# A change to a kernel

A Trainium2 kernel in Tile. Each change is traced through the code before it is run; then its result is given, and at the end why.

## The inputs

From the reference program:

~~~python
D_MODEL = 1024
BATCH = 1
SEQ = 512
DEPTH = 2
DEC_BATCH = 1
DEC_SEQ = 64
PAST_LEN = 512
CHUNK = 64
N_A_LAYERS = DEPTH // 2
N_B_LAYERS = DEPTH - N_A_LAYERS
CONV_WIDTH = 31
CONV_STATE = CONV_WIDTH - 1
N_HEADS = 16
HEAD_DIM = D_MODEL // N_HEADS
N_KV_HEADS = 4
GROUP = N_HEADS // N_KV_HEADS
D_FF = -(-8 * D_MODEL // (3 * 256)) * 256
Q_BLOCK = 128
EPS = 1e-6
kernel_name = "yoco_conformer_conv_stick_breaking_stream_step"
_drawn_inputs = setup_inputs
def setup_inputs(seed: int = 0) -> dict:
    key = jax.random.key(seed)
    ks = jax.random.split(key, 24)
    f32 = jnp.float32
    D, HD, KVD = D_MODEL, N_HEADS * HEAD_DIM, N_KV_HEADS * HEAD_DIM
    def nrm(k, shape, scale):
        return jax.random.normal(k, shape, f32) * scale
    def gain(k, shape):
        return 1.0 + 0.05 * jax.random.normal(k, shape, f32)
    return {
        "x_prompt": nrm(ks[0], (BATCH, SEQ, D), 1.0),
        "x_sample": nrm(ks[1], (DEC_BATCH, DEC_SEQ, D), 1.0),
        "state_conv": nrm(ks[2], (N_A_LAYERS, DEC_BATCH, CONV_STATE, D), 0.5),
        "cache_k": nrm(ks[3], (DEC_BATCH, PAST_LEN, N_KV_HEADS, HEAD_DIM), 1.0),
        "cache_v": nrm(ks[4], (DEC_BATCH, PAST_LEN, N_KV_HEADS, HEAD_DIM), 1.0),
        "a_norm_g": gain(ks[5], (N_A_LAYERS, D)),
        "conv_w_in": nrm(ks[6], (N_A_LAYERS, D, 2 * D), D ** -0.5),
        "conv_b_in": nrm(ks[7], (N_A_LAYERS, 2 * D), 0.02),
        "conv_w_dw": nrm(ks[8], (N_A_LAYERS, CONV_WIDTH, D), CONV_WIDTH ** -0.5),
        "conv_b_dw": nrm(ks[9], (N_A_LAYERS, D), 0.02),
        "conv_ln_g": gain(ks[10], (N_A_LAYERS, D)),
        "conv_ln_b": nrm(ks[11], (N_A_LAYERS, D), 0.02),
        "conv_w_out": nrm(ks[12], (N_A_LAYERS, D, D), D ** -0.5),
        "conv_b_out": nrm(ks[13], (N_A_LAYERS, D), 0.02),
        "kv_norm_g": gain(ks[14], (D,)),
        "w_kv": nrm(ks[15], (D, 2 * KVD), D ** -0.5),
        "b_norm_g": gain(ks[16], (N_B_LAYERS, D)),
        "w_q": nrm(ks[17], (N_B_LAYERS, D, HD), D ** -0.5),
        "w_o": nrm(ks[18], (N_B_LAYERS, HD, D), HD ** -0.5),
        "ffn_norm_g": gain(ks[19], (DEPTH, D)),
        "ffn_w_gu": nrm(ks[20], (DEPTH, D, 2 * D_FF), D ** -0.5),
        "ffn_w_down": nrm(ks[21], (DEPTH, D_FF, D), D_FF ** -0.5),
        "final_norm_g": gain(ks[22], (D,)),
    }
def setup_inputs(seed=0):
    import zlib
    import numpy as np
    out = dict(_drawn_inputs(seed))
    spreads = {}
    factors = {'conv_ln_b': 4.063, 'b_norm_g': 5.208}
    for name, (base, spread) in spreads.items():
        noise = np.random.default_rng([zlib.crc32(name.encode()), seed]).standard_normal(out[name].shape)
        drawn = base * np.exp(spread * noise) if base else spread * noise
        out[name] = __import__('jax').numpy.asarray(drawn.astype(out[name].dtype))
    for name, factor in factors.items():
        out[name] = (out[name] * factor).astype(out[name].dtype)
    return out
~~~

## The kernel

This version passes the check below. Parts that the changes do not touch are left out, as marked.

~~~python
import concourse.bass as bass
from concourse import mybir
F32 = mybir.dt.float32
F32R = mybir.dt.float32r
BF16 = mybir.dt.bfloat16
AF = mybir.ActivationFunctionType
ALU = mybir.AluOpType
E = mybir.EngineType
P = 128
D = 1024
NC = D // P
SEQ = 512
DEC = 64
T = SEQ + DEC
HA = T // 2
W = 31
# ... lines 17 to 24 left out
YW = UW - CS
# ... lines 26 to 33 left out
N_PE = (4, 6, 6, 8, 13, 12, 15, 16)
# ... lines 35 to 57 left out
ORDER = (0, 4, 1, 5, 2, 6, 3, 7)
DK = ((0, 6), (6, 14), (14, 22))
PAIRS = ((0, 4), (1, 5), (2, 6), (3, 7))
# ... lines 61 to 64 left out
FIRST = ((("b0", "b1"), ("b4", "b5")), (("b4", "b5"), ("b0", "b1")))
FIRST_ALONE = (("b2", "b3", "b0"), ("b2", "b3", "b4"))
# ... lines 67 to 74 left out
class Plan:
# ... lines 76 to 82 left out
        self.port = 0.0
    def op(self, eng, cost, fn, reads=(), writes=(), lat=0.0, group=None, bias=0.0, urgent=False, port=False):
        i, deps = len(self.ops), set()
        for k in reads:
            if k in self.w:
                deps.add(self.w[k])
            self.r.setdefault(k, []).append(i)
        for k in writes:
            deps.update(self.r.pop(k, ()))
            if k in self.w:
                deps.add(self.w[k])
            self.w[k] = i
        deps.discard(i)
        self.ops.append((eng, cost, fn, deps, lat, group, bias, urgent, port or eng == "Pool"))
        self.end.append(0.0)
    def edge(self, d, i):
        a, b = self.ops[d], self.ops[i]
        return a[4] + (self.SAME.get(a[0], 0.0) if a[0] == b[0] else max(0.2 if a[0] == "PE" else 0.0, self.TO.get(b[0], 0.2)))
    def order(self):
# ... lines 102 to 104 left out
        for i in range(n0, n):
# ... lines 106 to 108 left out
            for d in new:
                succ[d].append(i)
# ... lines 111 to 121 left out
        for i in range(n0, n):
            if not left[i]:
                ready.setdefault(self.ops[i][0], []).append(i)
        for _ in range(n - n0):
            best = None
            for e, lst in ready.items():
                if lst:
                    t = max(self.free.get(e, 0.0), min(avail[i] for i in lst))
# ... lines 130 to 146 left out
            for j in succ[i]:
                avail[j] = max(avail[j], self.end[i] + self.edge(i, j))
                left[j] -= 1
                if not left[j]:
                    ready.setdefault(self.ops[j][0], []).append(j)
# ... lines 152 to 158 left out
def build(tc, xT, vec, st, ck, cv, w_in, w_out, gu, down, wk, wv, wq, wo, yT, csp, css, kp, ks, vp, vs):
    nc = tc.nc
    from contextlib import ExitStack
    ctx = ExitStack()
    base = ctx.enter_context(tc.tile_pool(name="base", bufs=1))
    wpool = ctx.enter_context(tc.tile_pool(name="wpool", bufs=1))
    xpool = ctx.enter_context(tc.tile_pool(name="xpool", bufs=1))
    kpool = ctx.enter_context(tc.tile_pool(name="kpool", bufs=1))
    psum = []
    def psum_pool(name):
        if psum:
            psum.pop().close()
        psum.append(ExitStack())
        return psum[0].enter_context(tc.tile_pool(name=name, bufs=1, space=bass.MemoryType.PSUM, reuse_waits="tile"))
    pp = psum_pool("pp0")
    srcs, units, tile_units, jobs = [], [], {}, []
    def src(ap, n):
        srcs.append((ap, n))
        return len(srcs) - 1
    def direct(ap, n):
        i = src(ap, n)
        tile_units[i] = []
        for a in range(0, n, 512):
            tile_units[i].append(len(units))
            units.append(("raw", i, a, min(n - a, 512)))
    def fast(pairs, k, order=FAST):
        w, first = k * P, len(jobs)
        lo = [src(p[0], 2 * w) for p in pairs]
        up = [src(p[1], 2 * w) for p in pairs]
        jobs.extend((i0, i1, k, {}) for i0, i1 in zip(lo, up))
        for m in order:
            for j in range(first, len(jobs)):
                i0, i1, _, us = jobs[j]
                us[m] = len(units)
                units.append({1: ("raw", i0, 0, w), 2: ("raw", i0, w, w), 4: ("raw", i1, w, w)}.get(m, ("sum", j, m, w)))
    def ffn_srcs(l):
        direct(gu[l, 0], 1024)
        direct(gu[l, NF], 1024)
# ... lines 197 to 203 stand in the diff
                if last:
                    for m in PAIRS[3]:
                        direct(down[l, m][:, a * P : b * P], (b - a) * P)
    ends = []
    for c in range(NC):
        for o in (NC, 0):
            direct(w_in[c + o], 1024)
    ends.append((len(srcs), len(units)))
    for m in ORDER:
        direct(w_out[m], 1024)
    ffn_srcs(0)
    ends.append((len(srcs), len(units)))
    for t in range(2):
        direct(wk[t], 1024)
    for t in range(2):
        direct(wv[t], 1024)
    for m in range(NC):
        direct(wq[m], 1024)
    for m in range(NC):
        direct(wo[0, m], 512)
    ends.append((len(srcs), len(units)))
    for m in ORDER:
        direct(wo[1, m], 512)
    ffn_srcs(1)
    ends.append((len(srcs), len(units)))
    h_all = base.tile([P, NC, T], F32, name="h")
    h = [h_all[:, c, :] for c in range(NC)]
    X = {}
    def load_raw(i, tag):
        ap, n = srcs[i]
        X[("raw", i)] = t = wide(tag).tile([P, 1024], F32, name=f"wr{i}", tag=tag)
        nc.sync.dma_start(t[:, :n], ap)
    def wide(tag):
        return wpool if tag in WPOOL else cur[0]
    vecs = base.tile([P, NV], F32, name="vecs")
    nc.sync.dma_start(vecs[:, :V_DW], vec[:, :V_DW])
    first = wpool.tile([P, 1024], F32, name="wr0", tag="wr0")
# ... lines 241 to 265 left out
        X[key] = (pool or cur[0]).tile(list(shape), dt, name="_".join(map(str, key)), tag=tag)
        return X[key]
    cur = [base]
    def act(n, scaled=True):
        return 0.186 + n * 0.000834 if scaled else 0.16 + n * 0.000715
    def dve(n, ptr=False):
        return n / 960 + (0.13 if ptr else 0.07)
# ... lines 273 to 278 left out
    def newps(key, tag):
        if isinstance(tag, tuple):
            def f():
                X[key] = [tile(key + (q,), t, (P, 512), pool=pp) for q, t in enumerate(tag)]
            op("PE", 0.0, f, writes=list(tag))
        else:
            op("PE", 0.0, lambda: tile(key, tag, (P, 1024), pool=pp), writes=both(tag))
    def table(name, reads=()):
# ... lines 287 to 293 left out
    for u, (kind, i, _, _) in enumerate(units):
# ... lines 295 to 301 left out
    def advance():
# ... lines 303 to 311 left out
        while pos["unit"] < len(units):
# ... lines 313 to 322 left out
            for q in list(raw_at):
                if last_use[q] == u:
                    free["wr"].append(raw_at.pop(q))
# ... lines 326 to 328 left out
    def sum_op(j, m, tag, x, y, sub=True):
        n = jobs[j][2] * P
        def f(e):
            t = tile(("S", j, m), tag, (P, 512))
            eng(e).tensor_tensor(t[:, :n], x[1](), y[1](), op=ALU.subtract if sub else ALU.add)
# ... lines 334 to 352 left out
    def sum_after(j, m):
        i0, _, k, _ = jobs[j]
        n = k * P
        if m == 6:
            t = X[("St", j, 6)]
            def f(e):
                X[("S", j, 3)] = v = X[("S", j, 6)]
                eng(e).tensor_tensor(v[:, :n], X[("raw", i0)][:, n : 2 * n], v[:, :n], op=ALU.subtract)
            op(S_ENG[3], cst(S_ENG[3], n), lambda: f(S_ENG[3]), reads=[raw_at[i0]], writes=[t], port=True)
        else:
            free["S"].append(X[("St", j, m)])
    def split_unit(u, tag):
# ... lines 365 to 367 left out
        if kind == "sum":
# ... lines 369 to 371 left out
            def get():
                return X[("S", i, a)][:, :n]
        else:
            st = (raw_at[i], int(a > 0))
            le = lo_eng[0]
            def get():
# ... lines 378 to 383 left out
        def hi():
            if not bank:
                place()
            nc.scalar.activation(X[("w", u)][0][:, :n], get(), AF.Copy)
        def hi_bank():
            place()
            t = tile(("hp", u), bank, (P, 512), F32R, pool=pp)
            nc.scalar.activation(t[:, :n], get(), AF.Copy)
        def lo():
            a, b = X[("hp", u) if bank else ("w", u)], X[("w", u)][1]
            a = a if bank else a[0]
            eng(le).tensor_tensor(b[:, :n], get(), a.bitcast(F32)[:, :n], op=ALU.subtract)
        if bank:
            le = "DVE"
            op("ACT", act(n, False), hi_bank, reads=[st], writes=[bank, th, tl])
            op("ACT", act(n, False), hi, reads=[st], writes=[th])
            op(le, cst(le, n), lo, reads=[st, bank], writes=[tl])
        else:
            op("ACT", act(n, False), hi, reads=[st], writes=[th, tl])
            op(le, cst(le, n), lo, reads=[st, th], writes=[tl], port=True)
# ... lines 404 to 407 left out
    def drop(*us):
        for u in us:
            free["w"].append(unit_at[u])
        advance()
    def take():
        while pos["tile"] not in tile_units:
            pos["tile"] += 1
        pos["tile"] += 1
        return pos["tile"] - 1
# ... lines 417 to 421 left out
    def by_part(tag):
        return [(tag, 0), (tag, 1)]
# ... lines 424 to 429 left out
    def by_half(x):
        return [tuple(t[:, a : a + w] for t in x) for (a, w) in HALVES]
# ... lines 432 to 437 left out
    def mm_ops(dst, tag, wi, xkeys, start=True, stop=True, halves=(0, 1), xdeps=None, order=None, keep=False):
        n = len(xkeys)
        for q, k in enumerate(order or range(n)):
            xk, u = xkeys[k], tile_units[wi][k // 4]
            def f(k=k, xk=xk, u=u, q=q):
                hi, lo = X[("w", u)]
                o = full(X[dst])
                s = slice(k % 4 * P, (k % 4 + 1) * P)
                for j in range(3):
                    for hf in halves:
                        v = X[xk][hf]
                        xh, xl = v() if callable(v) else v
                        nc.tensor.matmul(
                            o[hf], (hi, hi, lo)[j][:, s], (xh, xl, xh)[j],
                            start=(start and q == 0 and j == 0), stop=(stop and q == n - 1 and j == 2),
                        )
            deps = xdeps(xk) if xdeps else [xk + ("h",), xk + ("l",)]
            if isinstance(tag, tuple):
                out = [tag[hf] for hf in halves]
            else:
                out = [tag] if len(halves) == 2 else [(tag, halves[0])]
            op("PE", 3 * len(halves) * pe(HA), f, reads=wkeys(u) + deps, writes=out, group=None if wi < 2 * NC else (wi, halves))
        if not keep:
            drop(*tile_units[wi])
# ... lines 462 to 526 left out
    def sums_op(key, tag, parts, halves=(0, 1), segs=None, bias=99.0):
        for j, (t, dep) in enumerate(parts):
            def f(j=j, t=t):
                for hf in halves:
                    o = full(X[key])[hf]
                    for i, (q, a, n) in enumerate(segs[hf] if segs else ((0,) + HALVES[hf],)):
# ... lines 533 to 537 left out
    def split_x(c, g):
        def hi():
            a, b = (xpool.tile([P, T], F32R, name=f"x{p}{c}_{g}", tag=f"x{p}{c}") for p in "hl")
            X[("xt", c)] = (a, b)
            X[("x", c)] = by_half((a, b))
            nc.scalar.activation(a, h[c], AF.Copy, scale=col(g + c))
        def lo():
            a, b = X[("xt", c)]
            nc.vector.scalar_tensor_tensor(b, h[c], col(g + c), a.bitcast(F32), op0=ALU.mult, op1=ALU.subtract)
        op("ACT", act(T), hi, reads=H(c) + ["vecs"], writes=[("x", c, "h")] + by_part(f"xh{c}") + by_part(f"xl{c}"))
        op("DVE", dve(T, True), lo, reads=H(c) + [("x", c, "h")], writes=[("x", c, "l")], port=True)
    xkeys = [("x", c) for c in range(NC)]
    def add_h(m, key, tag, bias=None):
        def f():
            for p, (a, n) in zip(full(X[key]), HALVES):
                hs = h[m][:, a : a + n]
                if bias is None:
                    nc.vector.tensor_tensor(hs, p, hs, op=ALU.add)
                else:
                    nc.vector.scalar_tensor_tensor(hs, p, col(bias), hs, op0=ALU.add, op1=ALU.add)
        op("DVE", dve(T, bias is not None) + 0.07, f, reads=tags(tag), writes=H(m))
    conv_pool = ExitStack()
    cp = conv_pool.enter_context(tc.tile_pool(name="conv", bufs=1, reuse_waits="tile"))
# ... lines 561 to 565 left out
    prs = [0]
# ... lines 567 to 570 left out
    def warm(n):
        newps(("warm",), "p2")
# ... lines 573 to 579 left out
    for c in range(NC):
        sqx.append(cp.tile([P, YW], F32, name=f"sqx{c}", tag=f"y{c}")[:, :T])
# ... lines 582 to 590 left out
    wi = take()
    newps(("pg", 0), "p0")
    mm_ops(("pg", 0), "p0", wi, xkeys)
    newps(("cs",), "p3")
# ... lines 595 to 597 left out
        op(e, cst(e, T), f, reads=[("y", b)], writes=[("y", a)], port=True)
# ... lines 599 to 602 left out
    op("ACT", 0.36, lambda: nc.scalar.activation(dw2[:, :, 0], vecs[:, V_DW:NV], AF.Copy), reads=["vecdw"], writes=["dwh"])
    op("DVE", 0.33, lambda: nc.vector.tensor_tensor(dw2[:, :, 1], vecs[:, V_DW:NV], dwf[:, :, 0], op=ALU.subtract), reads=["dwh"], writes=["dwl"], port=True)
    def taps(c):
        ts = [t for t in range(W) if t % 2 or t // 2 >= N_PE[c]]
        return ts[: len(ts) - N_POOL[c]], ts[len(ts) - N_POOL[c] :]
# ... lines 608 to 638 left out
    def conv(c):
# ... lines 640 to 643 left out
        def hi():
            nc.scalar.activation(tile(("uh", c), "uh", (P, UW), F32R), X[("u", c)], AF.Copy)
        def lo():
            nc.vector.tensor_tensor(tile(("ul", c), "ul", (P, UW), F32R), X[("u", c)], X[("uh", c)].bitcast(F32), op=ALU.subtract)
        op("ACT", act(UW, False), hi, reads=[ut], writes=["uh"])
        op("DVE", dve(UW), lo, reads=[ut, "uh"], writes=["ul"], port=True)
        n = N_PE[c]
        for i in range(n):
            k = c * W + 2 * i
            def f(i=i, k=k):
                d = tile(("dg", c, i), f"dg{i}", (P, 2, P), F32R)
                for j in range(2):
                    nc.scalar.activation(d[:, j, :], ident, AF.Copy, scale=dwf[:, k, j : j + 1])
# ... lines 657 to 665 left out
        newps(("py", c), yt)
        for i in range(n):
            def f(i=i):
                d, uh, ul = X[("dg", c, i)], X[("uh", c)], X[("ul", c)]
                for j, (a, b) in enumerate(((0, uh), (0, ul), (1, uh))):
# ... lines 671 to 676 left out
        for i, t in enumerate(dts):
# ... lines 678 to 685 left out
        for i, t in enumerate(pts):
            m = prs[0] % N_PR
            prs[0] += bool(i)
            def f(i=i, t=t, m=m):
# ... lines 690 to 692 left out
                else:
                    nc.scalar.activation(tile(("pr", c, i), f"pr{m}", (P, YW)), src, AF.Copy, scale=wt)
# ... lines 695 to 709 left out
        op("DVE", dve(YW), lambda: nc.vector.tensor_tensor(X[dst], X[dst], X[src], op=ALU.add), reads=[sk], writes=[dk], port=True)
# ... lines 711 to 716 left out
            op("DVE", dve(YW), lambda: nc.vector.tensor_tensor(tile(("ys",), "ys", (P, YW)), X[("y", 0)], X[("y", 1)], op=ALU.add), reads=[("y", 0), ("y", 1)], writes=["ys"], port=True)
# ... lines 718 to 729 left out
    for c in range(NC):
        if c:
            wi = take()
            newps(("pg", c), "p0")
            mm_ops(("pg", c), "p0", wi, xkeys)
        gate(c)
        wi = take()
        newps(("pa", c), "p1")
        mm_ops(("pa", c), "p1", wi, xkeys)
        glu(c)
        if c == K_AT:
            newps(("pk",), "p0")
# ... lines 742 to 745 left out
            op("ACT", act(YW, False), lambda: nc.scalar.activation(tile(("kneg",), "kneg", (P, YW)), X[("pk",)][:, YO : YO + YW], AF.Copy), reads=["p0"], writes=["kneg"])
            op("DVE", dve(YW, True), lambda: nc.vector.scalar_tensor_tensor(X[("ys",)], X[("kneg",)], 4.0, X[("ys",)], op0=ALU.mult, op1=ALU.add), reads=["kneg"], writes=["ys"], port=True)
# ... lines 748 to 751 left out
    newps(("cl",), "p0")
    newps(("cl2",), "p1")
# ... lines 754 to 762 left out
    def g():
        nc.vector.scalar_tensor_tensor(var(), X[("cl2",)][:, O0 : O0 + T], 1.0 / D, var(), op0=ALU.mult, op1=ALU.subtract)
    op("ACT", act(T), f, reads=["p0"], writes=["ta"], urgent=True)
    op("DVE", dve(T, True), g, reads=["p1"], writes=["ta"], urgent=True)
    op("DVE", 0.08 + T / 1920, lambda: nc.vector.tensor_scalar(var(), var(), 0.0, EPS, op0=ALU.max, op1=ALU.add), writes=["ta"], urgent=True, port=True)
# ... lines 768 to 771 left out
    def f():
        nc.scalar.activation(tile(("nm",), "nm", (P, T)), X[("cl",)][:, O0 : O0 + T], AF.Copy, scale=-1.0 / D)
    if ZF_POOL:
        op("ACT", act(T, False), f, reads=["p0"], writes=["nm"])
    for c in range(NC):
        zt = f"pr{prs[0] % N_PR}"
        prs[0] += 1
# ... lines 779 to 796 left out
        def hi(c=c):
            a, b = (xpool.tile([P, T], F32R, name=f"z{p}{c}", tag=f"x{p}{c}") for p in "hl")
            X[("z", c)] = by_half((a, b))
            X[("zt", c)] = (a, b)
            nc.scalar.activation(a, X[("zf", c)][:, :T], AF.Copy)
        def lo(c=c):
            a, b = X[("zt", c)]
            nc.vector.tensor_tensor(b, X[("zf", c)][:, :T], a.bitcast(F32), op=ALU.subtract)
# ... lines 805 to 813 left out
        op("ACT", act(T, False), hi, reads=[zt], writes=[("x", c, "h"), ("x", c, "l"), ("z", c, "h")], urgent=c == 0)
        op("DVE", dve(T), lo, reads=[zt, ("z", c, "h")], writes=[("z", c, "l")], urgent=c == 0, port=True)
# ... lines 816 to 822 left out
    def single(order="fx"):
        for q in order:
            if spots[q]:
                return spots[q].pop(0)
        raise AssertionError("no place")
    def give(tag):
        spots[tag[0]].append(tag)
    def spot_tile(key, tag, dt=F32):
        return tile(key, tag, (P, T), dt, pool=xpool if tag[0] == "x" else None)
    def operands(res, gk, srcs_, engs, order, last=False, plain=False):
        lo_h, up_h = slice(0, HA), slice(HA, T)
        res.extend({} for _ in srcs_)
        def pair(c, name, get, reads, prods, two):
# ... lines 836 to 838 left out
            else:
                tags = [single(order) for _ in range(1 + two)]
            hk, lk = ([(tags[0], 0)], [(tags[0], 1)]) if len(tags) == 1 else map(by_part, tags)
            def hi():
                if not two:
                    t = spot_tile(k, tags[0], F32R)
                    X[k] = (t[:, lo_h], t[:, up_h])
                elif len(tags) == 1:
                    t = tile(k, tags[0], (P, 2, T), F32R, pool=kpool)
                    X[k] = (t[:, 0, :], t[:, 1, :])
                else:
                    X[k] = tuple(spot_tile(k + (q,), t, F32R) for q, t in enumerate(tags))
                nc.scalar.activation(X[k][0], get(), AF.Copy)
            def lo():
                a, b = X[k]
                nc.vector.tensor_tensor(b, get(), a.bitcast(F32), op=ALU.subtract)
            n = T if two else HA
            op("ACT", act(n, False), hi, reads=reads, writes=hk + lk)
            op("DVE", dve(n), lo, reads=reads + hk, writes=lk, port=True)
            use = [len(prods)]
            for q, p in enumerate(prods):
                sl = slice(q * HA, q * HA + HA)
                res[c][p] = ((lambda k=k, sl=sl: tuple(t[:, sl] if two else t for t in X[k])), hk + lk, use, tags)
        def sums(c):
            lo_src, up_src, (l0, l1), (u0, u1), _ = srcs_[c]
            ta, tb = single(order), single(order)
            ka, kb = (gk, c, "ta"), (gk, c, "tb")
            def t1(e):
                spot_tile(ka, ta)
                e.tensor_tensor(X[ka][:, lo_h], lo_src()[:, up_h], lo_src()[:, lo_h], op=ALU.subtract)
            def t7(e):
                e.tensor_tensor(X[ka][:, up_h], up_src()[:, up_h], lo_src()[:, up_h], op=ALU.subtract)
            def t6(e):
                spot_tile(kb, tb)
                e.tensor_tensor(X[kb][:, lo_h], up_src()[:, up_h], X[ka][:, lo_h], op=ALU.subtract)
            def t4(e):
                e.tensor_tensor(X[kb][:, up_h], up_src()[:, lo_h], X[kb][:, lo_h], op=ALU.subtract)
            lst = (
                (t1, [l0, l1], by_part(ta)), (t7, [l1, u1], [(ta, 1)]),
                (t6, [u1, (ta, 0)], by_part(tb)), (t4, [u0, (tb, 0)], [(tb, 1)]),
# ... lines 879 to 881 left out
            pair(c, "b57", lambda: X[ka], by_part(ta), (5, 7), True)
            give(ta)
            pair(c, "b64", lambda: X[kb], by_part(tb), (6, 4), True)
            give(tb)
        for c, (lo_src, up_src, (l0, l1), uk, _) in enumerate(srcs_):
            yield 1 + 3 * plain
            if plain:
                pair(c, "b2", up_src, uk, (2, 3), True)
                pair(c, "b12", lambda lo_src=lo_src: lo_src()[:, up_h], [l1], ("12",), False)
            pair(c, "b1", lambda lo_src=lo_src: lo_src()[:, lo_h], [l0], (1,), False)
        for c in range(len(srcs_)):
            yield 6
            sums(c)
        for c, (lo_src, up_src, (_, l1), uk, done) in enumerate(srcs_):
            yield 2 + last
            if not plain:
                pair(c, "b2", up_src, uk, (2, 3), True)
            if last:
                pair(c, "b12", lambda lo_src=lo_src: lo_src()[:, up_h], [l1], ("12",), False)
            for t in done:
                give(t)
    todo_ = []
    def prepare_operands(reserve=0, force=False):
        while todo_:
            gen, need = todo_[0]
            if need and not force and len(spots["x"]) + len(spots["f"]) - reserve < need:
                break
            need = next(gen, None)
            if need is None:
                todo_.pop(0)
            else:
                todo_[0] = (gen, need)
    def product(j, m, ops_, bank, start):
        u = jobs[j][3][m]
        for q, o in enumerate(ops_):
            get, deps, use, tags = o[m]
            def f(q=q, get=get):
                hi, lo = X[("w", u)]
                xh, xl = get()
                out = X[("j", j, bank)][:, :HA]
                s = slice(q * P, q * P + P)
                for i, (a, b) in enumerate(((hi, xh), (hi, xl), (lo, xh))):
# ... lines 924 to 928 left out
    def used(ops_, m):
        for o in ops_:
            _, _, use, tags = o[m]
            use[0] -= 1
            if not use[0]:
                for t in tags:
                    give(t)
    jn = [0]
    def run_jobs(ops_, evacs, last, banks=("b0", "b1", "b2", "b3", "b4", "b5"), order=FAST):
        js = range(jn[0], jn[0] + len(evacs))
        jn[0] += len(evacs)
        for q, j in enumerate(js):
            for i, bank in enumerate("ABC"):
                X[("jb", j, bank)] = tag = banks[3 * q + i]
                op("PE", 0.0, lambda j=j, bank=bank, tag=tag: tile(("j", j, bank), tag, (P, 512), pool=pp), writes=[tag])
        for m in order:
# ... lines 945 to 948 left out
            if last:
                used(ops_, m)
                prepare_operands()
    def ffn(l, mixer, g_next, nrm_next, x_busy, k_busy):
# ... lines 953 to 955 left out
        free["wr"].append("wr3")
# ... lines 957 to 963 left out
        r0t = single()
        xt, xops = {}, []
        def scale():
            newps(cs, ("b6", "b7"))
            sums_op(cs, ("b6", "b7"), [(lambda: nrm.ss(0), "ss0")])
            def f():
                r0 = spot_tile(("r0", l), r0t)
# ... lines 971 to 975 left out
            op("ACT", act(T) + 0.19, f, reads=["b6", "b7", "tbl"], writes=by_part(r0t))
            op("ACT", act(T), g, reads=["tbl"], writes=by_part(r0t))
        def rest():
# ... lines 979 to 992 left out
            op("DVE", dve(T), g, reads=by_part(r0t), writes=["sq1"], port=True)
            op("DVE", dve(T), g, reads=by_part(r0t), writes=["sq1"], port=True)
# ... lines 995 to 997 left out
            give(r0t)
        def scaled(m):
            xt[m] = single()
            def f():
                nc.vector.scalar_tensor_tensor(spot_tile(("xs", l, m), xt[m]), h[m], col(V_FG + l * NC + m), X[("r0", l)], op0=ALU.mult, op1=ALU.mult)
            op("DVE", dve(T, True), f, reads=H(m) + by_part(r0t), writes=by_part(xt[m]), port=True)
        def x_operands(c):
            res = []
            todo_.append((operands(res, ("x", l, c), [
                ((lambda: X[("xs", l, c)]), (lambda: X[("xs", l, c + 4)]), by_part(xt[c]), by_part(xt[c + 4]), (xt[c], xt[c + 4]))
            ], TX_ENG, "fx", plain=True), 0))
            prepare_operands(force=True)
            xops.extend(res)
        if l:
            for i, m in enumerate(ORDER[:4]):
                nrm.add_to(0, not i, m)
            scale()
        for i, m in enumerate(ORDER):
# ... lines 1016 to 1021 left out
            if l or i > 2:
                for q in ORDER[:4] if i == 3 and not l else (m,):
# ... lines 1024 to 1027 left out
        hbanks.extend(("b6", "b7"))
# ... lines 1029 to 1031 left out
        at = []
        def gate_up(m, evacs):
            tg, tu = single("xf"), single("xf")
            kg, ku = ("t1", l, m), ("a", l, m)
            lo, up = slice(0, HA), slice(HA, T)
            at.append(tu)
            def copy(k, tag, sl, get, bank, first):
                part = int(sl.start > 0)
                def f():
                    t = spot_tile(k, tag) if first else X[k]
                    nc.scalar.activation(t[:, sl], get(), AF.Copy)
                op("ACT", act(HA, False), f, reads=[bank], writes=by_part(tag) if first else [(tag, part)])
            def add(k, tag, sl, get, bank):
                part = int(sl.start > 0)
                op("DVE", dve(HA), lambda: nc.vector.tensor_tensor(X[k][:, sl], get(), X[k][:, sl], op=ALU.add), reads=[bank], writes=[(tag, part)])
            def evac(p, get, bank):
                if p in ("t0", "t1", "a0", "a1"):
                    copy(*((kg, tg) if p[0] == "t" else (ku, tu)), (lo, up)[int(p[1])], get, bank, p[1] == "0")
                elif p == 1:
                    copy(kg, tg, lo, get, bank, True)
                elif p == 7:
                    copy(ku, tu, up, get, bank, True)
                elif p == 6:
                    copy(ku, tu, lo, get, bank, False)
                elif p == 2:
                    add(kg, tg, lo, get, bank)
                elif p == 5:
                    add(ku, tu, up, get, bank)
                elif p == 4:
                    add(ku, tu, lo, get, bank)
                else:
                    copy(kg, tg, up, get, bank, False)
            evacs.append(evac)
            def scale_by(k):
                nc.gpsimd.tensor_tensor(X[k], X[k], r, op=ALU.mult)
            def finish():
                op("Pool", pool(T), lambda: scale_by(kg), reads=["r"], writes=by_part(tg))
                op("ACT", act(T, False), lambda: nc.scalar.activation(X[kg], X[kg], AF.Silu), reads=["tbl"], writes=by_part(tg))
                op("Pool", pool(T), lambda: scale_by(ku), reads=["r"], writes=by_part(tu))
                op("DVE", dve(T), lambda: nc.vector.tensor_tensor(X[ku], X[ku], X[kg], op=ALU.mult), reads=by_part(tg), writes=by_part(tu), port=True)
# ... lines 1072 to 1077 stand in the diff
            def val(m):
                return lambda: X[("a", l, m)]
            ts = [(val(m), val(m + n), by_part(at[m]), by_part(at[m + n]), (at[m], at[m + n])) for m in range(a, a + n)]
            todo_.append((operands(aops[g], ("a", l, g), ts, T_ENG, ("xf", "xf", "fx")[g], l == 1 and g == 2), 0))
        def plain(m, tags_):
            for q, o in enumerate(xops):
                X[("px", l, q)] = [o[1][0], o["12"][0]]
                X[("px", l, q + 4)] = [o[2][0], o[3][0]]
            def deps(xk):
                o = xops[xk[2] % 4]
                return o[1][1] + o["12"][1] if xk[2] < 4 else o[2][1]
            evacs = []
            finish = gate_up(m, evacs)
            for q, tag in enumerate(tags_):
                wi = take()
                newps(("pg", l, q), tag)
                mm_ops(("pg", l, q), tag, wi, [("px", l, c) for c in range(NC)], xdeps=deps, order=ORDER)
            for q, tag in enumerate(tags_):
                for hf in range(2):
                    evacs[0](("t", "a")[q] + str(hf), lambda q=q, hf=hf: full(X[("pg", l, q)])[hf], tag[hf])
            used(xops, "12")
            return finish
        plain(0, FIRST[l])()
        evacs = []
        finish = gate_up(1, evacs)
        run_jobs(xops, evacs, False, FIRST_ALONE[l], ALONE)
        finish()
        for m in range(2, NF, 2):
# ... lines 1106 to 1112 stand in the diff
                f()
        prepare_operands(force=True)
        table("natural_log_exp_and_others")
        def down_evac(pair):
            a, b = pair
            def evac(p, get, bank):
                m, hf = {1: (a, 0), 7: (b, 1), 6: (b, 0), 2: (a, 0), 5: (b, 1), 4: (b, 0), 3: (a, 1)}[p]
                sl = slice(hf * HA, hf * HA + HA)
                op("DVE", dve(HA), lambda: nc.vector.tensor_tensor(h[m][:, sl], get(), h[m][:, sl], op=ALU.add), reads=[bank], writes=[("h", m, hf)])
            return evac
        def finished(m):
            nrm_next.add(m, "DVE" if l == 1 and m in FIN_DVE else "Pool")
            if l == 1:
                out_gain(m)
# ... lines 1127 to 1133 stand in the diff
                run_jobs(aops[g], [down_evac(p) for p in prs], prs == PAIRS[2:])
                if g == 2 and len(prs) == 2:
                    for p in prs:
                        for m in p:
                            finished(m)
            prepare_operands(force=True)
        if g_next is not None:
            for m in ORDER:
                split_x(m, g_next)
        else:
            tail(l, aops[2], nrm_next, finished)
        flush()
        section()
        pool_.close()
    hg = {}
    def out_gain(m):
        if m in Y_POOL:
            hg[m] = single("xf")
            def f():
                nc.scalar.activation(spot_tile(("hg", m), hg[m]), h[m], AF.Copy, scale=col(V_FIN + m))
            op("ACT", act(T), f, reads=H(m), writes=by_part(hg[m]))
    def tail(l, ops_, nrm, finished):
        n = len(ops_)
        for q, o in enumerate(ops_):
            X[("ax", q)] = [o[1][0], o["12"][0]]
            X[("ax", n + q)] = [o[2][0], o[3][0]]
        axk = [("ax", q) for q in range(2 * n)]
        def deps(xk):
            o = ops_[xk[1] % n]
            return o[1][1] + o["12"][1] if xk[1] < n else o[2][1]
        for q in PAIRS[2]:
            finished(q)
        m, m2 = PAIRS[3]
        tag = {m: ("b3", "b4"), m2: ("b0", "b1")}
        wi = {q: take() for q in (m, m2)}
        for q in (m, m2):
            newps(("pd", q), tag[q])
        op("ACT", 0.0, lambda: nrm.ss(1), writes=both("ss1"))
        op("ACT", 0.0, lambda: tile(("sqc",), "sq1", (P, 5 * P), pool=base), writes=["sq1"])
        for hf, (a, n_) in enumerate(HALVES):
            sl = slice(a, a + n_)
            for q in (m, m2):
                mm_ops(("pd", q), tag[q], wi[q], axk, halves=(hf,), xdeps=deps, keep=not hf)
                def f(q=q, hf=hf, sl=sl):
                    nc.vector.tensor_tensor(h[q][:, sl], full(X[("pd", q)])[hf], h[q][:, sl], op=ALU.add)
# ... lines 1179 to 1187 left out
            for q in range(NC // 2):
                yk, yt = ("yo", q, hf), single("xf")
                def mk(yk=yk, yt=yt):
                    X[yk] = spot_tile(yk, yt).rearrange("p (c t) -> p c t", c=2)
                op("DVE", 0.0, mk, writes=by_part(yt))
                for c in (2 * q, 2 * q + 1):
# ... lines 1194 to 1199 left out
                    if c in Y_POOL:
                        op("Pool", pool(n_), f, reads=by_part(hg[c]) + [("r", hf)], writes=[(yt, c % 2)])
# ... lines 1202 to 1205 left out
                op("SP", 0.6, out, reads=by_part(yt), lat=2.0)
    def w_out_tile(i, m):
        tag = (("b4", "b5"), ("b2", "b3"), ("b0", "b1"))[i % 3]
        wi = take()
        k = ("po", m)
        newps(k, tag)
        mm_ops(k, tag, wi, [("z", c) for c in range(NC)], xdeps=lambda xk: [xk + ("h",), xk + ("l",)] + by_part(f"xh{xk[1]}") + by_part(f"xl{xk[1]}"))
        add_h(m, k, tag, V_BOUT + m)
# ... lines 1214 to 1246 left out
    nkv.rstd(("b4", "b5"))
    rc = att.tile([P, 5], F32, name="rc")
    op("PE", 0.0, lambda: tile(("rc",), "b7", (P, 512), pool=pp), writes=["b7"])
    def columns():
        for i, t in enumerate(TB):
            nc.tensor.matmul(X[("rc",)][:, i : i + 1], r[:, t : t + P], ident[:, 0:1], start=(i == 0), stop=True, skip_group_check=True)
    op("PE", 0.53, columns, reads=["r"], writes=["b7"])
    op("DVE", 0.1, lambda: nc.vector.tensor_copy(rc, X[("rc",)][:, 0:5]), reads=["b7"], writes=["rc"])
    op("Pool", 4.0, consts, writes=both("hs0") + both("hs1"))
    op("DVE", 1.5, consts2, reads=["hs0", "hs1"], writes=["consts", "sq0"], port=True)
    for t in range(2):
        ft, ht, lt = (("ob0", "ob1", "ob2"), ("ob3", "ob0", "ob1"))[t]
        wi = take()
        tag = (("b0", "b1"), ("b2", "b3"))[t]
        newps(("pk", t), tag)
        mm_ops(("pk", t), tag, wi, xkeys, order=ORDER)
# ... lines 1263 to 1273 left out
        def hi(t=t, ht=ht):
            nc.scalar.activation(tile(("kh", t), ht, (P, KW), F32R)[:, :KW], X[("kf", t)][:, :KW], AF.Copy)
        def lo(t=t, lt=lt):
            nc.vector.tensor_tensor(
                tile(("kl", t), lt, (P, KW), F32R)[:, :KW], X[("kf", t)][:, :KW], X[("kh", t)].bitcast(F32)[:, :KW], op=ALU.subtract
            )
# ... lines 1280 to 1288 left out
        op("ACT", act(KW, False), hi, reads=[ft], writes=[ht])
        op("DVE", dve(KW), lo, reads=[ft, ht], writes=[lt], port=True)
# ... lines 1291 to 1293 left out
    def vsplit(b, src, deps):
        def hi():
            nc.scalar.activation(by_head(vv[b], 4)[:, :, 0::3, :], by_head(src(), 2), AF.Copy)
        def lo():
            v = by_head(vv[b], 4)
            nc.vector.tensor_tensor(v[:, :, 1:3, :], by_head(src(), 2), v.bitcast(F32)[:, :, 0::3, :], op=ALU.subtract)
        op("ACT", act(256, False), hi, reads=list(deps), writes=[("v", b)])
        op("DVE", dve(256), lo, reads=list(deps), writes=[("v", b)], port=True)
# ... lines 1302 to 1307 left out
    vt = ["b6", "b7", "b4", "b5", "b2"]
    for i, tag in enumerate(vt):
        op("PE", 0.0, lambda i=i, tag=tag: tile(("pv", i), tag, (P, 512), pool=pp), writes=[tag])
    for w in range(2):
        wi = take()
        for i, tb in enumerate(TB):
            def f(w=w, wi=wi, i=i, tb=tb):
                o = X[("pv", i)][:, 0:256]
                for k in range(4):
                    wh_, wl_ = X[("w", tile_units[wi][k // 2])]
                    kk = slice(k % 2 * 256, k % 2 * 256 + 256)
                    xh, xl = X[("xt", 4 * w + k)]
                    for j, (a, b) in enumerate(((xh, wh_), (xl, wh_), (xh, wl_))):
# ... lines 1321 to 1325 left out
            op("PE", 12 * pe(256), f, reads=wkeys(tile_units[wi][0]) + wkeys(tile_units[wi][1]) + deps, writes=[vt[i]])
        drop(*tile_units[wi])
# ... lines 1328 to 1350 left out
    def queries(j, tag):
        wi = take()
        k = ("pq", j)
        newps(k, tag)
        mm_ops(k, tag, wi, xkeys)
# ... lines 1356 to 1365 left out
    def split_q(i, deps, src, n):
        tag = f"qd{2 * i % 3}"
        def hi():
            q = tile(("qd", 2 * i), tag, (P, 2, SEQ), F32R)
            nc.scalar.activation(q[:, 0, :n], src(), AF.Copy)
        def lo():
            q = X[("qd", 2 * i)]
            eng(Q_LO).tensor_tensor(q[:, 1, :n], src(), q.bitcast(F32)[:, 0, :n], op=ALU.subtract)
        op("ACT", act(n, False), hi, reads=deps, writes=[tag])
        op(Q_LO, cst(Q_LO, n), lo, reads=deps, writes=[tag], port=True)
# ... lines 1376 to 1387 left out
    def split_first():
        for e in range(2):
            tag = f"qd{e}"
            rows = slice(64 * e, 64 * e + 64)
            for o in (rows.start, 64 - rows.start):
                def hi(e=e, o=o, tag=tag, rows=rows):
                    if o == rows.start:
                        tile(("qd", e), tag, (P, 2, SEQ), F32R)
                    nc.scalar.activation(X[("qd", e)][o : o + 64, 0, :], X[("q", 0)][rows, :SEQ], AF.Copy)
                def lo(e=e, o=o, rows=rows):
                    q = X[("qd", e)]
                    nc.vector.tensor_tensor(q[o : o + 64, 1, :], X[("q", 0)][rows, :SEQ], q.bitcast(F32)[rows, 0, :], op=ALU.subtract)
                part = o // 64
                op("ACT", act(SEQ, False), hi, reads=["ss1"], writes=[(tag, "h", part)] + ([tag] if o == rows.start else []), urgent=True)
                op("DVE", dve(SEQ), lo, reads=["ss1", (tag, "h", e)], writes=[(tag, "l", part)], urgent=True, port=True)
# ... lines 1403 to 1406 left out
    banks = ["b3", "b6", "b4", "b5", "b2"]
# ... lines 1408 to 1423 left out
    def parts(key, tag, tk, tt, sl, le, he="DVE"):
        n = sl.stop - sl.start
        def hi():
            o = place(key, tag, (P, 2, 256 if key[0] == "a" else SEQ), F32R)[:, 0, sl]
            if he == "ACT":
                nc.scalar.activation(o, X[tk][:, sl], AF.Copy)
            else:
                nc.vector.tensor_copy(o, X[tk][:, sl])
        def lo():
            q = X[key]
            eng(le).tensor_tensor(q[:, 1, sl], X[tk][:, sl], q.bitcast(F32)[:, 0, sl], op=ALU.subtract)
        if he == "ACT":
            op("ACT", act(n, False), hi, reads=[tt], writes=both(tag))
        else:
            op("DVE", 0.08 + n / 1920, hi, reads=[tt], writes=both(tag), port=True)
        op(le, cst(le, n), lo, reads=[tt, (tag, 0)], writes=[(tag, 1)], port=True)
    def oplace(j):
        return [f"ob{j}"] if j < 4 else [("k", 0)] if j < 6 else [("x", j, "h"), ("x", j, "l")]
    def stages(un):
        z, sp, later, at = [None] * 3, [], [], [[], [], []]
# ... lines 1444 to 1472 left out
        def stage_s(pi):
# ... lines 1474 to 1489 left out
            for (b, o, q0, q1) in un.pieces[pi]:
                sp.append((b, o, q0, q1, key, tag))
            if pi == 0:
# ... lines 1493 to 1498 left out
                later.append((ak, atag))
        def stage_t(pi):
            zz, zk = z[pi]
            mms, deps = [], set()
            for (b, o, q0, q1) in un.pieces[pi]:
# ... lines 1504 to 1507 left out
                for (b2, o2, p0, p1, key, tag) in sp[2 if pi else 0 :]:
                    if b2 >= b:
                        deps.update((tag, x) for x in range(2))
                        s0, s1 = max(q0, p0), min(q1, p1)
                        for x in range(2):
                            mms.append((o + s0 - q0, s1 - s0, b2 == b, key, x, o2 + s0 - p0))
            def f():
                for i, (a, n, same, key, x, c) in enumerate(mms):
# ... lines 1516 to 1520 left out
        def stage_e(pi):
# ... lines 1522 to 1528 left out
            for (b, o, q0, q1) in un.pieces[pi]:
                at[pi].append((b, o, q0, q1, key, tag))
        def stage_v(pi):
            off = 256 * un.t + 128 * un.e
            n = len(at[pi])
            def f():
                av = X[(vb,)]
                for i, (b, o, q0, q1, key, tag) in enumerate(at[pi]):
# ... lines 1537 to 1541 left out
            deps = sorted({(s[5], q) for s in at[pi] for q in range(2)}) + [("v", un.vb + s[0]) for s in at[pi]]
            op("PE", sum(2 * pe(s[3] - s[2]) for s in at[pi]), f, reads=deps, writes=[vb])
# ... lines 1544 to 1547 left out
            def shift():
                nc.scalar.activation(oc[m, :w], X[(vb,)][c, :w], AF.Copy)
# ... lines 1550 to 1556 left out
            for (j, a, b, o) in jobs:
                def hi(j=j, a=a, b=b, o=o):
                    if ("oh", j) not in X:
                        if j < 6:
                            o2 = tile(("ob", j), f"ob{j}" if j < 4 else f"k{j - 4}", (P, KW), F32R, pool=None if j < 4 else kpool)
                            X[("oh", j)], X[("ol", j)] = o2[:, 0:T], o2[:, T:KW]
                        else:
                            X[("oh", j)], X[("ol", j)] = (xpool.tile([P, T], F32R, name=f"o{q}{j}", tag=f"x{q}{j}") for q in "hl")
                        X[("o", j)] = by_half((X[("oh", j)], X[("ol", j)]))
                    nc.vector.tensor_copy(X[("oh", j)][:, a:b], oc[:, o : o + b - a])
                def lo(j=j, a=a, b=b, o=o):
                    nc.gpsimd.tensor_tensor(
                        X[("ol", j)][:, a:b], oc[:, o : o + b - a], X[("oh", j)].bitcast(F32)[:, a:b], op=ALU.subtract
                    )
# ... lines 1571 to 1608 left out
    def oproj(i, m, tag):
        wi = take()
# ... lines 1611 to 1656 left out
def _prep(x_prompt, x_sample, state_conv, cache_k, cache_v, a_norm_g, conv_w_in, conv_b_in, conv_w_dw, conv_b_dw,
# ... lines 1658 to 1682 left out
    a = dict(
# ... lines 1684 to 1691 left out
        down=np.stack([tiles(ffn_w_down[i]) for i in range(2)]),
# ... lines 1693 to 1727 left out
~~~

## The check

Each version is built for the chip and then run in the instruction-level simulator with its race detector on. The run must end, and the outputs must be finite and agree with the reference within bounds. A version can fail by a data race, a semaphore race, a deadlock, NaN or inf, wrong values, a read of memory that it has not written, or a refusal by the build. The simulator fills memory that was never written with NaN and refuses most reads of bytes that still belong to an earlier tile. Tile gives a tile its slot at its first write; tiles of one tag take their slots in the order in which the code first writes them, while other ready work may be reordered; a deadlock over slots is found when the kernel is built.

## Change 1, to the kernel above

~~~diff
--- before.py
+++ after.py
@@ -197,7 +197,10 @@
         fast([(gu[l, 1], gu[l, 1 + NF])], 4, ALONE)
         for m in range(2, NF, 2):
             fast([(gu[l, q], gu[l, q + NF]) for q in (m, m + 1)], 4)
-        for g, (a, b) in enumerate(DK):
+        a, b = DK[0]
+        for m in ORDER:
+            direct(down[l, m][:, a * P : b * P], (b - a) * P)
+        for a, b in DK[1:]:
             for prs in PAIRS[:2], PAIRS[2:]:
                 last = l == 1 and b == NF and prs == PAIRS[2:]
                 fast([[down[l, m][:, a * P : b * P] for m in p] for p in (prs[:1] if last else prs)], (b - a) // 2)
@@ -1072,6 +1075,24 @@
                 give(tg)
             return finish
         aops = [[], [], []]
+        atags = []
+        def plain_operands():
+            for m in range(*DK[0]):
+                yield 2
+                tags_ = [single(), single()]
+                atags.extend(tags_)
+                k = ("ap", l, m)
+                def hi(m=m, k=k, tags_=tags_):
+                    X[("at", l, m)] = ts = [spot_tile(k + (q,), t, F32R) for q, t in enumerate(tags_)]
+                    X[k] = by_half(ts)
+                    nc.scalar.activation(ts[0], X[("a", l, m)], AF.Copy)
+                def lo(m=m):
+                    a, b = X[("at", l, m)]
+                    nc.vector.tensor_tensor(b, X[("a", l, m)], a.bitcast(F32), op=ALU.subtract)
+                keys = [by_part(t) for t in tags_]
+                op("ACT", act(T, False), hi, reads=by_part(at[m]), writes=keys[0] + keys[1] + [k + ("h",)])
+                op("DVE", dve(T), lo, reads=by_part(at[m]) + keys[0], writes=keys[1] + [k + ("l",)], port=True)
+                give(at[m])
         def a_operands(g):
             a, b = DK[g]
             n = (b - a) // 2
@@ -1106,7 +1127,7 @@
             evacs = []
             finish = [gate_up(q, evacs) for q in (m, m + 1)]
             if m == NF - 2:
-                a_operands(0)
+                todo_.append((plain_operands(), 0))
                 prepare_operands()
             run_jobs(xops, evacs, m == NF - 2)
             for f in finish:
@@ -1127,7 +1148,17 @@
         for g in range(3):
             if g < 2:
                 a_operands(g + 1)
-            for prs in PAIRS[:2], PAIRS[2:]:
+            if not g:
+                for i, m in enumerate(ORDER):
+                    tag = (("b0", "b1"), ("b2", "b3"), ("b4", "b5"))[i % 3]
+                    prepare_operands()
+                    wi, k = take(), ("pd", l, m, 0)
+                    newps(k, tag)
+                    mm_ops(k, tag, wi, [("ap", l, q) for q in range(*DK[0])])
+                    add_h(m, k, tag)
+                for t in atags:
+                    give(t)
+            for prs in (PAIRS[:2], PAIRS[2:]) if g else ():
                 if l == 1 and g == 2 and prs == PAIRS[2:]:
                     prs = prs[:1]
                 prepare_operands()
~~~

### Trace

1. Hunks in order.
 - `ffn_srcs`: the `DK[0]` (0,6) down weights become eight `direct` sources of 768 columns in `ORDER`, replacing four fast jobs with k=3.
 - New `atags` and `plain_operands`: two spot tags per m for m=0..5, keys `("ap", l, m)`, one ACT copy and one DVE subtract; `at[m]` is given back.
 - At `m == NF - 2`, `todo_` gets `plain_operands` instead of `a_operands(0)`.
 - For g=0, eight plain tiles run on bank pairs b0/b1, b2/b3, b4/b5, followed by `add_h` and then `give` of all `atags`. The job loop runs only for g of 1 and 2.

2. Do sources and consumption stay in step? Sources run: gate/up 0 direct, gate/up 1 ALONE, ten fast pairs, eight down direct, then the DK[1] and DK[2] jobs. Consumption is `plain(0)` with two `take()`, then jobs, then eight `take()`. `take()` skips sources absent from `tile_units`, so fast sources are passed over. `jn[0]` advances only in `run_jobs`, and the g=0 jobs are gone from both sides. For l=1 the tail takes PAIRS[3] afterwards, as emitted. The sequences match.

3. Units. `direct(..., 768)` appends (0,512) and (512,256). In `mm_ops`, k=0..3 use unit 0 with slices 0..511. k=4,5 use unit 1 with slices 0..127 and 128..255, inside 256. A raw tile is 1024 wide, so 768 fits. `order` is None, so `xkeys[k]` is m=k and column block k of `down[l,m]`, the right contraction pairing. The unit `get()` lines are left out.

4. Arithmetic. The ACT copy writes F32R hi, and DVE writes lo = a - hi. `mm_ops` multiplies (hi,xh),(hi,xl),(lo,xh), the kernel's ordinary three products. `start` is set only at q=0, j=0 for each half, each half in its own bank. The six k ops chain through `writes=[b..]`. `add_h(m, k, tag)` has no bias and adds both halves into `h[m]`. The sum over m=0..5 plus groups 6..21 covers all 22 tiles once. Values are right.

5. Banks, first, middle and last trips: i=0 b0/b1, i=3 b0/b1 again, i=7 b2/b3. `newps` writes the tags and `add_h` reads them, so i=3 comes after the evacuation of i=0. The following `run_jobs` writes tags b0..b5 and waits through the same keys. VectorE takes one PSUM input and one SBUF input here, which the Trainium skill's PSUM page allows.

6. Closures and names. `hi(m=m, k=k, tags_=tags_)` and `lo(m=m)` bind per trip. `X[k] = by_half(ts)` gives tuples, so `callable(v)` is false and `xh, xl = v` unpacks. `X[("at", l, m)]` is set by `hi` before `lo`, since `lo` reads `keys[0]`, which `hi` writes. All of m=0..5 finished their gate/up registration long before the generator starts.

7. Can `single()` run out? `plain_operands` takes 12 tags and gives 6: net 6. The removed operands took, per c, one for b1, up to four from the sums and two for b2, less the two given in `done`. That is up to 15 net for n=3, so pressure drops. At the end of g=0 the 12 tags return before `prepare_operands(force=True)`, so group 1 starts with the same free spots as before.

8. Is the handover of `at[m]` covered? Both `hi` and `lo` list `by_part(at[m])` as reads, and the next owner lists it as a write. The planner orders them; this closes.

9. Is the handover of `atags` covered? The operand ops write `by_part(t)` and also `k + ("h",)` and `k + ("l",)`. The plain tiles call `mm_ops(k, tag, wi, [...])` without `xdeps`, so the operand reads registered are `[xk + ("h",), xk + ("l",)]` only. No matmul registers a read of `(t, 0)` or `(t, 1)`. After the loop `give(t)` returns the tags, and the group 1 operands in `pair` write `hk + lk`, which are `by_part` of those tags. `Plan.op` takes dependencies from `self.r.pop(k)` and `self.w`. For these keys it finds `hi` and `lo`, never the 48 matmul ops. So the planner has no edge from the down matmuls to the next owner of the spot.

10. Do other places cover this? `w_out_tile` passes `xdeps` adding `by_part(f"xh{xk[1]}")` and `by_part(f"xl{xk[1]}")`. `plain` and `tail` use deps taken from the operand's `hk + lk`. The z split writes `("x", c, "h")`, and `oplace` names the same keys. Every printed handover into spots carries a key; only the new one does not.

11. Effect on order. `order` computes, per engine, the earliest time at which a ready op can start; the lines that choose the op are left out. A group 1 `hi` in a given-back tag reads `at` data finished in the gate/up phase, so it becomes ready early. The last plain tiles still wait for raw loads, weight slots and banks. The new owner's ACT copy can therefore be emitted ahead of matmuls that read the old `ap` tile and ahead of the ACT splits of their weights.

12. Consequence. Spot tags have one slot (`bufs=1`). The new tile's first write needs the old tile's release, which depends on all accessors, the later matmuls included. Those need weight copies from ACT placed behind the blocked write. If the blocked write holds its engine's place, the chain closes: ACT write, release, matmul, weight split, ACT. If other ready work passes it, the graph remains acyclic, since everything a down matmul needs was registered before the new owner. The overwrite itself is guarded, so silent wrong values are unlikely.

13. Correction to the scope of step 11: group 1 first drains the spots already free during g=0, because `pop(0)` takes older entries and `give` appends. Only later operands land in `atags`. With up to 20 net tags for n=4 plus temporaries, reuse before the end of g=0 is still likely. The selection and flush lines are left out.

14. Weighing. Arithmetic, indices, banks and capacity close. The one open fault is the missing tag reads of step 9, whose likely first showing is a slot deadlock at build. It depends on the planner's order and on whether blocked writes are passed. The forecast leans slightly to that deadlock, with a pass close behind.

Verdict before the run: it deadlocks (chance of passing: 42 in 100).

### Result

The version deadlocked.

~~~text
DeadlockException: Deadlock detected!
Tile wr72_6627 (needed by I-6628, InstDMACopy from kernel.py::238) is waiting for a slot of tag 'wr2' of pool 'wpool' (bufs=1); all of that tag's slots are held by wr68_6273.
Tile ('a', 0, 2)_1_ta_6457 (needed by I-6458, InstTensorTensor from kernel.py::871) is waiting for a slot of tag 'f6' of pool 'act0' (bufs=1); all of that tag's slots are held by ap_0_3_0_6416.
Tile pd_0_1_0_1_6618 (needed by I-6620, InstMatmult from kernel.py::453) is waiting for a slot of tag 'b5' of pool 'pp1' (bufs=1); all of that tag's slots are held by j_20_C_6568.
If the tiles on a line above must be live at the same time, raise bufs= for their tag or give some of them another tag.
  line 1745, in kernel: with tile.TileContext(nc) as tc:
~~~

## Trying a fix

Step 9 found it: the plain down matmuls register no read of `atags`. Here `('a', 0, 2)_1_ta_6457` waits for `f6`, held by `ap_0_3_0_6416`; `wr72_6627` on `wr2` and `pd_0_1_0_1_6618` on `b5` wait too. The `mm_ops` call must register both tags' reads before `give(t)`.

~~~diff
--- before.py
+++ after.py
@@ -1155,5 +1155,8 @@
                     wi, k = take(), ("pd", l, m, 0)
                     newps(k, tag)
-                    mm_ops(k, tag, wi, [("ap", l, q) for q in range(*DK[0])])
+                    mm_ops(
+                        k, tag, wi, [("ap", l, q) for q in range(*DK[0])],
+                        xdeps=lambda xk: [xk + ("h",), xk + ("l",)] + by_part(atags[2 * xk[2]]) + by_part(atags[2 * xk[2] + 1]),
+                    )
                     add_h(m, k, tag)
                 for t in atags:
~~~

`atags` holds two tags per m in the order 0 to 5, so `2 * xk[2]` picks the right pair. All 48 matmul ops now read those keys before the tags are given back, and the planner must place the next owner's write after them. No tag, bank or weight tile is added. The remaining risk is a second cycle, through weight slots or banks, that the first hid; a pass is likely. Chance of passing: 84 in 100.

The patched version passed the check.

The run confirms that the missing tag reads caused the deadlock, and no second cycle showed; the patched version was not run on a chip. The patch cures the fault for the check. It keeps the eight plain down tiles, and the order it adds is what the single slots already need: the old tile's readers come before the next owner's write.

## Why change 1 failed

In `Plan.op` a write gets an edge from earlier reads only if they were registered under the same key, so a reader under private keys is invisible to a recycled tag's next owner. Before the change, `operands` kept `hk + lk` beside each product, and `used` gave the tags back only after the last product; that `product` registers those keys as reads is likely, as its `op` line is left out.

On a chip. The build stops while the instructions are being ordered, so no program exists and nothing reaches a chip.

The trace in hindsight. Step 9 decided it: the 8 tiles times 6 `mm_ops` entries, 48, register no read of the tags; the code and the passing run of the patched version confirm it.

Step 12's chain "ACT write, release, matmul, weight split, ACT" does not fit the message: the blocked first write is an InstTensorTensor, the sum `ta`, not an ACT copy. Steps 9 and 11 looked at group 1 operands, but the reported owner belongs to group 2. So step 13's "reuse before the end of g=0 is still likely" is not what the message shows for `f6`: that owner is registered only after `a_operands(2)`, when g is 1.

Step 12's open doubt, whether a blocked write is passed by other work, is settled: it was not passed far enough, and the build stopped. Steps 11 to 13 rested on left-out selection and flush lines; the engine of the sum stays unprinted.

Step 7's last conclusion, that group 1 "starts with the same free spots as before", does not follow: `a_operands(1)` is queued before the eight plain tiles, and `prepare_operands()` in their loop can start group 1 while `atags` are still held.

To carry over. When a change puts operands into recycled single-slot tags under a hand-made planner, check that each consumer registers a read of the same tag keys that the next owner writes, not only of private ready keys, unless other edges already order it before that write.
